# A change to a kernel

A Trainium2 kernel in raw Bass. Each change is traced through the code before it is run; then its result is given, and at the end why.

## The inputs

From the reference program:

~~~python
D_MODEL = 2048
BATCH = 1
SEQ = 256
DEPTH = 1
CHUNK = 64
EPS = 1e-6
S5_GROUPS = 32
S5_GROUP_DIM = 16
S5_WIDTH = S5_GROUPS * S5_GROUP_DIM
S5_STATE = 64
S5_DT_MIN = 1e-3
S5_DT_MAX = 1e-1
HG_HEADS = 6
HG_DK = 128
HG_DV = 128
HG_KEY_WIDTH = HG_HEADS * HG_DK
HG_WIDTH = HG_HEADS * HG_DV
ML_HEADS = 4
ML_DH = 192
ML_WIDTH = ML_HEADS * ML_DH
ML_CONV = 4
MIX_WIDTH = S5_WIDTH + HG_WIDTH + ML_WIDTH
N_BRANCH = 3
FFN_DIM = 5632
FFN_CONV = 3
IN_WIDTHS = (S5_WIDTH,
             HG_KEY_WIDTH, HG_KEY_WIDTH,
             HG_WIDTH, HG_WIDTH,
             ML_WIDTH, ML_WIDTH, ML_WIDTH,
             ML_HEADS, ML_HEADS,
             N_BRANCH * D_MODEL)
IN_TOTAL = 12040
_first_inputs = first_inputs
_narrow_inputs = first_inputs
Q_BLOCK = 128
D_PLE = 256
POOL_WIDTH = D_MODEL // 2
POOL_WINDOWS = (2, 4, 8, 16)
POOL_GROUPS = len(POOL_WINDOWS)
POOL_GROUP_WIDTH = POOL_WIDTH // POOL_GROUPS
V_HEAD = 128
MLA_HEADS = (D_MODEL // 2) // V_HEAD
QK_NOPE = 128
def setup_inputs(seed=0):
    out = dict(first_inputs(seed))
    for name, value in second_inputs(seed + 1).items():
        if name != "x":
            out[name + "_2"] = value
    return out
def setup_inputs(seed=0):
    import zlib
    import numpy as np
    out = dict(_drawn_inputs(seed))
    spreads = {}
    factors = {'mix_norm_gain_2': 8.0,
     'pool_scale_2': 7.062,
     'q_lat_gain_2': 8.0,
     'kv_lat_gain_2': 8.0,
     'w_uq_2': 4.839,
     'w_ukv_2': 3.541,
     'q_norm_gain_2': 8.0,
     'k_norm_gain_2': 8.0,
     'ffn_norm_gain_2': 8.0,
     'expert_u_2': 2.759,
     'ple_norm_gain_2': 64.0,
     'p_2': 3.546,
     'w_ple_gate_2': 5.296,
     'w_ple_proj_2': 3.546}
    for name, (base, spread) in spreads.items():
        noise = np.random.default_rng([zlib.crc32(name.encode()), seed]).standard_normal(out[name].shape)
        drawn = base * np.exp(spread * noise) if base else spread * noise
        out[name] = __import__('jax').numpy.asarray(drawn.astype(out[name].dtype))
    for name, factor in factors.items():
        out[name] = (out[name] * factor).astype(out[name].dtype)
    return out
~~~

## The kernel

This version passes the check below. Parts that the changes do not touch are left out, as marked.

~~~python
from contextlib import ExitStack
import numpy as np
import concourse.bass as bass
from concourse import mybir
F32 = mybir.dt.float32
F32R = mybir.dt.float32r
I32 = mybir.dt.int32
U32 = mybir.dt.uint32
ALU = mybir.AluOpType
ACT = mybir.ActivationFunctionType
AX = mybir.AxisListType
P = 128
T = 256
D = 2048
KD = D // P
EPS = 1e-6
SLOTS = 2
# ... lines 18 to 20 left out
HG = 6
MH, MD = 4, 192
FT = 44
# ... lines 24 to 26 left out
NK = 128
# ... lines 28 to 32 left out
ROUND = 1.5 * 2 ** 23
GATES_1 = 16
# ... lines 35 to 44 stand in the diff
                  ("v", 1), ("v2", 5), ("o", 6), ("if", 1), ("ga", GATES_1 - LATE), ("ga2", LATE), ("qk", 2), ("gb", 16), ("merge", 32),
                  ("wout", 16), ("up", 2 * FT), ("down", FT), ("in2", 17), ("uq", 2), ("uqr", 1),
                  ("pool", 1), ("ukn", 2), ("ukv", 2), ("wout2", 16), ("pq", 16), ("subk", 1),
                  ("eu", NK), ("ev", NK), ("pp", 2), ("pg", 16)):
    PANELS[_name] = _n
    _n += _k
NPANELS = _n
def _runs():
    names, runs = list(PANELS) + [None], []
    for a, b in zip(names, names[1:]):
        first, end, split = PANELS[a], NPANELS if b is None else PANELS[b], a in SPLIT
# ... lines 56 to 60 left out
ML_FIRST, ML_HEADS, ML_PER_HEAD, ML_ALL = 2, 7, 3, 19 + GATES_1
def ml_panel(j):
    return PANELS["cx"] + j if j < ML_FIRST else PANELS["cx2"] + j - ML_FIRST
SPLIT = ("v2", "o", "if", "ga", "ga2", "gb", "merge", "wout", "up", "down", "in2", "wout2", "pq", "eu", "ev", "pg")
# ... lines 65 to 87 left out
CC = {}
_n = 0
for _name, _k in (("ident", P), ("ones", P), ("iota", P), ("invfreq", 1), ("perm", 64), ("lane", 1), ("pick", 7)):
    CC[_name] = _n
    _n += _k
NCONST = _n
# ... lines 94 to 101 left out
OUT = {}
# ... lines 103 to 105 left out
    OUT[_name] = _n
# ... lines 107 to 114 left out
class Count:
    def __init__(self, eng, sem):
        self.eng, self.sem, self.base, self.i, self.per, self.k = eng, sem, 0, None, 0, 0
    def value(self):
        return self.base + self.k if self.i is None else self.i * self.per + (self.base + self.k)
    def mark(self, ins):
        ins.then_inc(self.sem, 1)
        self.k += 1
    def link(self, ins):
        self.mark(ins)
        self.eng.wait_ge(self.sem, self.value())
    def enter(self, i, per):
        self.base, self.k, self.i, self.per = self.base + self.k, 0, i, per
    def leave(self, times):
        assert self.k == self.per, (self.k, self.per)
        self.base, self.k, self.i = self.base + times * self.per, 0, None
def two_blocks_kernel(nc, xT, stream, params, consts, mixc, pT, pos, outT):
    ctx = ExitStack()
    with ctx:
# ... lines 134 to 139 left out
        con = sb("con", [P, NCONST])
# ... lines 141 to 143 left out
        with nc.sbuf_tensor("parked", [P, 8192], F32) as parked:
# ... lines 145 to 149 left out
        def within(name, at, n, dt):
            with nc.sbuf_tensor("below_" + name, [P, at], F32), nc.sbuf_tensor(name, [P, n], dt) as a:
                pass
            return a
# ... lines 154 to 157 left out
        alo = within("alo", AT2 + 8192, KD * T, F32R)
        with nc.sbuf_tensor("mhl", [P, 2 * KD * T], F32R) as mhl:
# ... lines 160 to 165 stand in the diff
        ps = ctx.enter_context(nc.psum_tensor("ps", [P, 8, BANK], F32))
        gates = nc.dram_tensor("gates", (NK * P * T, 1), F32, kind="Internal").ap()
# ... lines 168 to 176 left out
        def nx(n=KD):
            return area2(12288, n * T)
# ... lines 179 to 194 left out
        ZU, ZQ, ZF, ZI, ZG, ZC, ZV, ZO, ZIF, ZGA, ZGB = 0, 4, 10, 16, 22, 28, 34, 40, 46, 47, 63
# ... lines 196 to 201 left out
        hk = zt(ZF, HG)
        hcum = area(W1, HG * T)
        hds = [area(W1 + 1536, 8 * T), zt(ZGA + 6, 8)]
# ... lines 205 to 222 left out
            return ylo_all[:, k * T:(k + n) * T]
        hn1 = zt(ZGB, KD)
# ... lines 225 to 231 stand in the diff
        sq_final = area2(AT2, KD * T)
        sq_attn = area2(AT2, KD * T)
# ... lines 234 to 237 left out
        posi = area2(at2 + 14336 + 5 * T, T, 64).bitcast(I32)
# ... lines 239 to 249 left out
        A = area3(0, NK * T)
# ... lines 251 to 274 left out
        par_in, con_in, mix_in, pos_in, p_in, out_st = (sem(s) for s in ("par_in", "con_in", "mix_in", "pos_in", "p_in", "out_st"))
# ... lines 276 to 284 left out
        tile_hi, tile_lo = sem("tile_hi"), sem("tile_lo")
# ... lines 286 to 289 left out
        panel_done = sem("panel_done")
        evac_done = sem("evac_done")
# ... lines 292 to 294 left out
        S = {k: sem(k) for k in (
            "s5_dt", "s5_mi", "s5_ma", "s5_bcopied", "s5_angle", "s5_sin", "s5_bu", "s5_state", "s5_y",
            "s5_pre", "s5_gelu", "s5_glu", "s5_sig", "ya_done",
            "hg_lbx", "hg_lbe", "hg_sig", "hg_silu", "hg_f", "hg_ln", "hg_exp", "hg_decay", "hg_eq", "hg_ek",
            "hg_sc", "hg_masked", "hg_vt", "hg_vtc", "hg_o", "hg_oc", "hg_sq", "hg_ss", "hg_ms", "hg_rt",
            "yb_done", "ml_conv", "ml_ca", "ml_qk", "ml_qkc", "ml_ax", "ml_e", "ml_e1", "ml_ln", "ml_rows",
# ... lines 301 to 309 left out
        def turn(i, per, v):
            return v if i is None else i * per + v
        def wait_landed(eng, n, q, i=None, per=0):
            eng.wait_ge(landed[4 * (n % SLOTS) + q], turn(i, 16 * per // SLOTS, 16 * (n // SLOTS + 1)))
        def high_quarter(act, n, g, i=None, per=0):
            s, before = split_index(n), split_before(n)
            wait_landed(act, n, g, i, per)
            if before is not None and g < 3:
                act.wait_ge(quarter_used, turn(i, 3 * per, 3 * (s - 1) + g + 1))
            elif before is not None:
                act.wait_ge(panel_done, turn(i, per, before + 1))
            act.activation(quarters(whi, g), quarters(ring[:, n % SLOTS, :], g), ACT.Copy).then_inc(w_hi, 1)
        def high_parts(act, n, i=None, per=0):
            for g in range(4):
                high_quarter(act, n, g, i, per)
        def rests(eng, n, i=None, per=0):
            first, done = (0, w_lo_pool) if eng is nc.gpsimd else (1, w_lo_dve)
            for g in (first, first + 2):
                eng.wait_ge(w_hi, turn(i, 4 * per, 4 * split_index(n) + g + 1))
                eng.tensor_tensor(quarters(wlo, g), quarters(ring[:, n % SLOTS, :], g), quarters(whi, g).bitcast(F32),
                                  ALU.subtract).then_inc(done, 1)
        def rests_all(eng, n, i=None, per=0):
            for g in range(4):
                eng.wait_ge(w_hi, turn(i, 4 * per, 4 * split_index(n) + g + 1))
                eng.tensor_tensor(quarters(wlo, g), quarters(ring[:, n % SLOTS, :], g), quarters(whi, g).bitcast(F32),
                                  ALU.subtract).then_inc((w_lo_pool, w_lo_dve)[g % 2], 1)
        def rests_three(pool, n):
            for g in range(3):
                pool.wait_ge(w_hi, 4 * split_index(n) + g + 1)
                if g == 1:
                    pool.wait_ge(w_lo_dve, 2 * split_index(n))
                pool.tensor_tensor(quarters(wlo, g), quarters(ring[:, n % SLOTS, :], g), quarters(whi, g).bitcast(F32),
                                   ALU.subtract).then_inc((w_lo_pool, w_lo_dve)[g % 2], 1)
# ... lines 343 to 347 left out
        def rests_loop(eng, n, count):
            turns = count // 4 if count >= 8 else 0
            if turns:
                with eng.Fori(0, turns) as i:
                    for j in range(4):
                        rests(eng, n + j, i, 4)
            for j in range(4 * turns, count):
                rests(eng, n + j)
        def parts_of(name):
            return {"merged": (mhi, mlo), "y": (ahi, alo)}.get(name, (xhi, xlo))
        def x_high(act, name, q, src, i=None):
            c = slice(4 * q * T, 4 * (q + 1) * T) if i is None else bass.ds(i * (4 * T), 4 * T)
            act.activation(parts_of(name)[0][:, c], src[:, c], ACT.Copy).then_inc(x_hi, 1)
        def tile(m, i):
            return slice(m * T, (m + 1) * T) if i is None else bass.ds(i * (4 * T) + m * T, T)
# ... lines 363 to 375 left out
        def fold(eng, r, sq, q, ready=True):
            if ready:
                eng.wait_ge(rms_sq, 4 * r + q + 1)
            done = folded_dve if eng is nc.vector else folded_pool
            c, first = slice(4 * q * T, 4 * (q + 1) * T), sq[:, 0:4 * T]
            eng.tensor_tensor(first, first, sq[:, c], ALU.add).then_inc(done, 1)
            eng.wait_ge(done, FOLD[r] + q)
        def rest_one(eng, n, g):
            eng.wait_ge(w_hi, 4 * split_index(n) + g + 1)
            eng.tensor_tensor(quarters(wlo, g), quarters(ring[:, n % SLOTS, :], g), quarters(whi, g).bitcast(F32),
                              ALU.subtract).then_inc((w_lo_pool, w_lo_dve)[g % 2], 1)
        def x_rest(eng, name, src, q):
            c = slice(4 * q * T, 4 * (q + 1) * T)
            hi, lo = parts_of(name)
# ... lines 390 to 394 left out
        def _(sp):
# ... lines 396 to 415 left out
            for first, end, split in RUNS:
                first, end = first + SLOTS, min(end + SLOTS, NPANELS)
                turns = (end - first) // 2 if end - first >= 4 else 0
# ... lines 419 to 430 left out
        def _(pe):
# ... lines 432 to 455 left out
            def project_split(n, p, name, i=None, pern=4, perp=4, x=(xhi, xlo), tiles=None, middle=None):
                if i is not None or p >= 4:
                    pe.wait_ge(evac_done, turn(i, perp, p - 3))
                for g in range(4):
                    quarter_ready(n, g, i, pern)
                    if name:
                        pe.wait_ge((x_lo_pool, x_lo_dve)[g % 2], XQ[name] // 2 + g // 2 + 1)
                    for k in range(4 * g, 4 * g + 4):
                        t = slice(k * T, (k + 1) * T)
                        if tiles:
                            pe.wait_ge(t_lo, TILES[tiles] + k + 1)
                        mm = products(ps[:, p % 4, 0:T], k, x[0][:, t], x[1][:, t], k == 0, k == KD - 1)
                    mm.then_inc(quarter_used if g < 3 else panel_done, 1)
                    if middle and g == 1:
                        middle()
# ... lines 471 to 480 left out
            def split_loop(n, p, count, name=None, tiles=None, middle=None):
                done = 1 if name or tiles else 0
                if done:
                    project_split(n, p, name, tiles=tiles, middle=middle)
                turns = (count - done) // 4
                if turns:
                    with pe.Fori(0, turns) as i:
                        for j in range(done, done + 4):
                            project_split(n + j, p + j, None, i)
                for j in range(done + 4 * turns, count):
                    project_split(n + j, p + j, None)
            def project_loop(n, p, count, src, first=None):
                done = 4 if p == 0 else 0
                turns = (count - done) // 4
# ... lines 495 to 503 left out
            def square_quarter(r, sq, tiles, q, bank=4, i=None):
                pe.wait_ge(rms_sq, turn(i, 1, 4 * r + q + 1))
# ... lines 506 to 519 left out
            def split_residual(n, p, name, r, sq):
                x = parts_of(name)
                for j in range(4):
                    project_split(n + j, p + j, name if j == 0 else None, x=x)
# ... lines 524 to 537 stand in the diff
                        mm.then_inc(quarter_used if g < 3 else panel_done, 1)
                one(0, first=True)
                turns = (count - 2) // 4
                with pe.Fori(0, turns) as i:
                    for k in range(1, 5):
                        one(k, i)
                for k in range(1 + 4 * turns, count):
                    one(k, end=(k == count - 1))
# ... lines 546 to 559 left out
            pe.wait_ge(panel_done, PANELS["s5"])
            pe.sem_inc(panel_done, 1)
            def s5_inputs(g):
                pe.wait_ge(evac_done, g + 1)
                if g:
                    pe.wait_ge(S["s5_pre"], g)
                for j in range(4):
                    rows = slice(32 * j, 32 * j + 32)
# ... lines 568 to 725 left out
            def merge(m, i=None):
# ... lines 727 to 730 left out
                if m >= 2:
                    pe.wait_ge(S["branch_read"], m - 1 if i is None else i * 4 + (m - 1))
                for g in range(4):
# ... lines 734 to 738 left out
                    mm.then_inc(quarter_used if g < 3 else panel_done, 1)
# ... lines 740 to 743 left out
                    merge(m, i)
            split_residual(PANELS["wout"], OUT["wout"], "merged", 1, nx())
# ... lines 746 to 761 stand in the diff
            split_loop(PANELS["in2"] + 14, OUT["in2"] + 14, 3)
            o = 0
            def small(n, blocks, src, m=P, width=P, last=False):
# ... lines 765 to 775 left out
                if last:
                    pe.wait_ge(S["at_q"], o)
                    pe.sem_inc(panel_done, 1)
            def values(c):
# ... lines 780 to 791 left out
                pe.sem_inc(panel_done, 1)
# ... lines 793 to 883 left out
            def half_panel(j, g):
# ... lines 885 to 890 left out
                first = j // HALF * HALF
# ... lines 892 to 898 left out
                mm.then_inc(quarter_used if g < 3 else panel_done, 1)
# ... lines 900 to 917 left out
            for b in range(2):
                if b:
                    pe.wait_ge(S["pk_sc"], 4)
                for c in range(16):
                    if c % 4 == 0 and b == 0:
                        pe.wait_ge(evac_done, OUT["eu"])
# ... lines 924 to 927 left out
            mm.then_inc(panel_done, 1)
            split_loop(PANELS["eu"], OUT["eu"], NARROW, "eu")
# ... lines 930 to 937 stand in the diff
                n = PANELS["pp"] + half
                arrive(n)
# ... lines 940 to 947 left out
                mm.then_inc(panel_done, 1)
            pe.wait_ge(S["pp_ev"], 4)
            project_split(PANELS["pg"], OUT["pg"], None, tiles="ple")
# ... lines 951 to 954 left out
        def _(dve):
            step = Count(dve, dve_step)
            evac = Count(dve, evac_done)
            L = step.link
            N = {}
            def tell(name, ins):
                if name not in N:
                    N[name] = Count(dve, S[name])
                N[name].link(ins)
            def tt(out, a, b, op):
                return dve.tensor_tensor(out, a, b, op)
            def ts(out, a, s1, s2, op0, op1=None):
                return dve.tensor_scalar(out, a, s1, s2, op0) if op1 is None else dve.tensor_scalar(out, a, s1, s2, op0, op1)
# ... lines 968 to 986 left out
            def reduce_angle(ang, turns):
                L(ts(turns, ang, 1 / TWO_PI, ROUND, ALU.mult, ALU.add))
                L(ts(turns, turns, ROUND, None, ALU.subtract))
                for part in (PI_A, PI_B, PI_C):
                    L(stt(ang, turns, -part, ang, ALU.mult, ALU.add))
                return ts(ang, ang, 3.1415925, -3.1415925, ALU.min, ALU.max)
# ... lines 993 to 1122 left out
            def decayed_queries(h):
                dve.wait_ge(S["hg_decay"], h + 1)
                q = zt(ZQ + h).unsqueeze(1).to_broadcast([P, 4, T])
                for half, out in enumerate(heqs[h % 2]):
# ... lines 1127 to 1139 stand in the diff
                    L(tt(hmk.rearrange("p (l t) -> p l t", t=BANK), ps[:, 4 + 2 * b:6 + 2 * b, :],
                         mc("hgmask", 8 * P).rearrange("p (l t) -> p l t", t=BANK), ALU.mult))
                    tell("hg_masked", dve.tensor_reduce(hms[:, b * P:(b + 1) * P], hmk.rearrange("p (l t) -> p t l", t=P),
                                                        AX.X, ALU.add))
                dve.wait_ge(S["hg_sc"], 3 * h + 3)
                tell("hg_masked", dve.tensor_copy(hms[:, T:3 * P], ps[:, 4, 0:P]))
# ... lines 1146 to 1152 stand in the diff
                x, w = zt(ZC + k), mca[:, k * T:(k + 1) * T]
                dve.wait_ge(evac_done, ZC + k + 1)
# ... lines 1155 to 1169 left out
            dve.wait_ge(evac_done, ZIF + 1)
# ... lines 1171 to 1223 left out
            def merge(m, i=None):
                v = (lambda c, per: c if i is None else i * per + c)
                gate = (lambda k: zt(k + m) if i is None else z[:, bass.ds(i * (4 * T) + (k + m) * T, T)])
# ... lines 1227 to 1257 left out
            dve.wait_ge(evac_done, OUT["wout"])
# ... lines 1259 to 1265 left out
            def ffn_pair(u, i=None):
                for half, f in ((0, fa), (1, fb)):
# ... lines 1268 to 1272 left out
                    dve.wait_ge(panel_done, turn(i, 4, PANELS["up"] + 2 * u + half + 1))
# ... lines 1274 to 1276 left out
                    L(stt(f[:, 1:T], fx[:, 0:T - 1], w(1), f[:, 1:T], ALU.mult, ALU.add))
                    evac.link(stt(f[:, 2:T], fx[:, 0:T - 2], w(0), f[:, 2:T], ALU.mult, ALU.add))
# ... lines 1279 to 1286 stand in the diff
                for u in range(2, 4):
# ... lines 1288 to 1294 stand in the diff
                for b in range(8):
                    c = slice(b * BANK, (b + 1) * BANK)
                    dve.wait_ge(S["row_turned"], 8 * r + b + 1)
                    tell("res_done", tt(res[:, c], src[:, c], ps[:, b, :], ALU.add))
# ... lines 1299 to 1313 stand in the diff
                    for k in range(1, 5):
                        tile_rest(k, src, before, i)
                        rests(dve, n + k, i, 4)
                    tile_c.leave(turns)
                for k in range(1 + 4 * turns, count):
# ... lines 1319 to 1352 stand in the diff
            project2(14)
            normalise(5, z2t(12, 4), z2t(12, 4), "kv_lat", 4, 5, lambda: project2(15))
            project2(16)
# ... lines 1356 to 1379 left out
            for c in range(8):
                if c < 7:
                    dve.wait_ge(S["po_y"], c + 1)
                else:
                    dve.wait_ge(panel_done, PANELS["pool"] + 1)
# ... lines 1385 to 1479 left out
            eu = PANELS["eu"] + 1
# ... lines 1481 to 1529 left out
            for n in range(eu, PANELS["eu"] + OWN + 1):
                rest_last(dve, n)
            dve.wait_ge(w_lo_pool, 2 * split_index(PANELS["eu"] + OWN + 1))
# ... lines 1533 to 1556 stand in the diff
                for k in range(1, 9):
                    gate(k + 1, i)
                    tile_rest(k, A, FT, i, 8)
# ... lines 1560 to 1577 left out
            def gate(j, i=None):
                if 1 < j < KD - 1:
                    rests(dve, PANELS["pg"] + j + 1, i, 4)
                dve.wait_ge(panel_done, turn(i, 4, PANELS["pg"] + j + 1))
                if j >= 2:
                    dve.wait_ge(S["gate_act"], turn(i, 4, j - 1))
                evac.link(tt(gx[j % 2], ps[:, j % 4, 0:T], rstd[:], ALU.mult))
            def finish(j, i=None):
                dve.wait_ge(S["gate_act"], turn(i, 4, j + 1))
# ... lines 1587 to 1606 left out
        def _(act):
            step = Count(act, act_step)
            evac = Count(act, evac_done)
            sq_c, rt_c = Count(act, rms_sq), Count(act, rms_rt)
            N = {}
            def tell(name, ins):
                if name not in N:
                    N[name] = Count(act, S[name])
                N[name].link(ins)
            def fn(out, x, f, **kw):
                return act.activation(out, x, f, **kw)
            def squares(src, dst, tiles, ready=None):
                for q in range(4):
                    if ready:
                        ready(q)
                    c = slice(q * tiles // 4 * T, (q + 1) * tiles // 4 * T)
                    sq_c.link(fn(dst[:, c], src[:, c], ACT.Square))
# ... lines 1624 to 1626 left out
            def high_and_squares(n, p, name, sq):
                with act.Fori(0, 4) as i:
                    sq_c.enter(i, 1)
                    for j in range(4):
                        high_parts(act, n + j, i, 4)
                        act.wait_ge(evac_done, i * 4 + (p + j + 1))
# ... lines 1633 to 1636 left out
            def high_loop(n, count):
                if count >= 4:
                    with act.Fori(0, count // 4) as i:
                        for j in range(4):
                            high_parts(act, n + j, i, 4)
                for j in range(count // 4 * 4, count):
                    high_parts(act, n + j)
            def accumulation_high(n, count, src, before, gated=None):
                def tile(k, i=None):
                    act.wait_ge(panel_done, turn(i, 4, n + k - 1))
                    if gated is not None:
# ... lines 1648 to 1654 stand in the diff
                        tile(k, i)
                        high_parts(act, n + k, i, 4)
                for k in range(1 + 4 * turns, count):
                    tile(k)
                    high_parts(act, n + k)
            def rows_out(n, rows):
                act.wait_ge(panel_done, n)
                for b in range(4, 8):
                    tell("row_act", fn(rows[:, b * BANK:(b + 1) * BANK], ps[:, b, :], ACT.Copy))
            def read_outputs(n, p, count, dst, at):
                turns = 0 if count < 8 else (count - 1) // 4 if is_split(n) else count // 4
                if turns:
                    with act.Fori(0, turns) as i:
                        evac.enter(i, 4)
                        for j in range(4):
                            if is_split(n):
                                high_parts(act, n + j + 1, i, 4)
                            act.wait_ge(panel_done, i * 4 + (n + j + 1))
                            evac.link(fn(dst[:, bass.ds(i * (4 * T) + (at + j) * T, T)], ps[:, (p + j) % 4, 0:T], ACT.Copy))
                        evac.leave(turns)
                for j in range(4 * turns, count):
                    if is_split(n) and j < count - 1:
                        high_parts(act, n + j + 1)
                    act.wait_ge(panel_done, n + j + 1)
                    evac.link(fn(dst[:, (at + j) * T:(at + j + 1) * T], ps[:, (p + j) % 4, 0:T], ACT.Copy))
            def read_ahead(n, p, count):
                for j in range(count):
                    if split_after(n + j) <= n + j + 2:
                        high_parts(act, split_after(n + j))
                    act.wait_ge(panel_done, n + j + 1)
# ... lines 1685 to 1688 left out
            squares(res, hn1, KD, lambda q: act.wait_ge(x_in[q], 16))
# ... lines 1690 to 1706 left out
            for m in range(4):
                if m < 3:
                    act.wait_ge(S["s5_glu"], m + 1)
                else:
                    act.wait_ge(panel_done, PANELS["glu"] + 1)
# ... lines 1712 to 1720 left out
            def decay(h):
                act.wait_ge(S["hg_exp"], h + 1)
                tell("hg_decay", fn(hds[h % 2], hds[h % 2], ACT.Exp))
# ... lines 1724 to 1726 left out
            def values(h):
                act.wait_ge(S["hg_vt"], h + 1)
                if h >= 2:
                    act.wait_ge(S["hg_o"], h - 1)
                tell("hg_vtc", fn(hvts[h % 2], ps[:, 6, 0:T], ACT.Copy))
# ... lines 1732 to 1742 stand in the diff
            tell("hg_sq", fn(zt(ZF, HG), yt(4, HG), ACT.Square))
            read_ahead(ml_panel(j), ZC + j, 3)
# ... lines 1745 to 1795 left out
            for k, n in Y_PARTS:
                fn(yhi(k, n), yt(k, n), ACT.Copy).then_inc(y_hi, 1)
            def gate(m, i=None):
                high_parts(act, PANELS["merge"] + 2 * m + 1, i, 8)
                act.wait_ge(panel_done, turn(i, 8, PANELS["merge"] + 2 * m + 1))
                if m >= 2:
                    act.wait_ge(S["branch_read"], m - 1 if i is None else i * 4 + (m - 1))
                evac.link(fn(mg[3 + m % 2], ps[:, (OUT["gc"] + m) % 4, 0:T], ACT.Sigmoid))
                high_parts(act, PANELS["merge"] + 2 * m + 2, i, 8)
# ... lines 1805 to 1818 left out
            def ffn_pair(u, i=None):
# ... lines 1820 to 1822 left out
                    root(1)
                act.wait_ge(evac_done, turn(i, 4, OUT["up"] + 2 * u + 1))
# ... lines 1825 to 1830 stand in the diff
                    ffn_pair(u, i)
                N["ff_silu"].leave(FT // 2 - 1)
            act.wait_ge(S["ff_out"], FT)
# ... lines 1834 to 1836 left out
            for m in range(KD):
                if m % 2 == 0:
                    act.wait_ge(S["res_done"], m // 2 + 1)
# ... lines 1840 to 1853 stand in the diff
            act.wait_ge(evac_done, OUT["in2"] + 8)
            squares(z2t(12, 4), sq[:, 4 * T:8 * T], 4)
            high_loop(PANELS["in2"] + 11, 2)
# ... lines 1857 to 1860 left out
            act.wait_ge(S["rp_angle"], 1)
            step.link(fn(cos, ang, ACT.Sin, scale=0.5))
            tell("rp_sin", fn(sin, ang, ACT.Sin))
            act.wait_ge(evac_done, OUT["in2"] + 9)
            tell("at_sq", fn(vkr, z2t(16)[0:64, :], ACT.Square))
            def take(o):
# ... lines 1867 to 1872 left out
                rows = 64 if 8 <= o < 16 else P
# ... lines 1874 to 1908 left out
            for j in range(HALF, KD):
                high_parts(act, PANELS["wout2"] + j + 1)
                act.wait_ge(evac_done, OUT["wout2"] + j + 1)
# ... lines 1912 to 1925 left out
            for g in range(8):
                if g < 7:
                    act.wait_ge(S["pk_s"], g + 1)
                else:
                    act.wait_ge(panel_done, PANELS["subk"] + 1)
                tell("pk_sc", fn(s12[:, g * BANK:(g + 1) * BANK], ps[:, 4 + g % 4, :], ACT.Copy))
            def experts(e, count):
                with act.Fori(0, count // 4) as i:
                    evac.enter(i, 4)
                    for j in range(4):
                        high_parts(act, PANELS["eu"] + e + j + 1, i, 4)
                        act.wait_ge(panel_done, i * 4 + (PANELS["eu"] + e + j + 1))
                        evac.link(fn(A[:, bass.ds(i * (4 * T) + (e + j) * T, T)], ps[:, j, 0:T], ACT.Gelu_apprx_tanh))
                    evac.leave(count // 4)
            experts(0, 24)
            act.wait_ge(S["pk_g"], 1)
# ... lines 1942 to 1955 stand in the diff
            def projected(b):
                if b % 4 < 3:
                    act.wait_ge(S["pp_out"], b // 4 * 3 + b % 4 + 1)
                else:
                    act.wait_ge(panel_done, PANELS["pp"] + b // 4 + 1)
# ... lines 1961 to 1973 left out
            def embed(m, i=None):
                if 1 < m < KD - 1:
                    high_parts(act, PANELS["pg"] + m + 1, i, 4)
                act.wait_ge(evac_done, turn(i, 4, OUT["pg"] + m + 1))
                if m >= 4:
                    act.wait_ge(S["out_ready"], turn(i, 4, m - 3))
# ... lines 1980 to 1990 left out
        def _(pool):
            def rests_alone(n, count):
                turns = count // 4 if count >= 8 else 0
                if turns:
                    with pool.Fori(0, turns) as i:
                        for j in range(4):
                            rests_all(pool, n + j, i, 4)
                for j in range(4 * turns, count):
# ... lines 1999 to 2016 stand in the diff
            rests_all(pool, PANELS["gb"])
            for k in range(1, GATES_SHARED + 1):
# ... lines 2019 to 2023 left out
            pool.dma_start(res[:], xT).then_inc(x_back, 16)
# ... lines 2025 to 2036 left out
            pool.dma_start(posi, pos).then_inc(pos_in, 16)
            pool.memset(zeros, 0.0).then_inc(S["zero_set"], 1)
            pool.wait_ge(S["zero_set"], 1)
            with pool.Fori(0, 16) as i:
                for j in range(4):
                    rests(pool, PANELS["up"] + 1 + j, i, 4)
# ... lines 2043 to 2051 stand in the diff
            for j in range(HALF + 1):
                rests_all(pool, PANELS["wout2"] + j)
# ... lines 2054 to 2059 left out
            pool.wait_ge(evac_done, OUT["wout2"] + KD)
            pool.dma_start(outT, res[:]).then_inc(res_parked, 16)
# ... lines 2062 to 2080 left out
            pool.wait_ge(panel_done, PANELS["ev"])
            pool.wait_ge(res_parked, 16)
            pool.dma_start(res2, outT).then_inc(res_back, 16)
            pool.wait_ge(w_lo_pool, 2 * split_index(PANELS["ev"] + 1))
            with pool.Fori(0, NK // 8 - 1) as i:
                for q in range(2):
                    for j in range(4):
                        rests(pool, PANELS["ev"] + 1 + 4 * q + j, i, 8)
                    pool.wait_ge(S["gated"], turn(i, 8, 4 * q + 4))
                    gate_load(q + 2, i)
            pool.wait_ge(panel_done, PANELS["ev"] + NK - 8)
# ... lines 2092 to 2108 left out
def _layout(i):
# ... lines 2110 to 2185 left out
    for name, src in (("mix", "mix_norm"), ("ffn", "ffn_norm"), ("final", "final_norm"), ("mix2", "mix_norm_gain_2"),
                      ("ffn2", "ffn_norm_gain_2"), ("ple", "ple_norm_gain_2"), ("s5_d", "s5_d"), ("b_glu", "s5_b_glu"),
                      ("hg_lb", "hg_lower_bounds"), ("hg_norm", "hg_norm"), ("conv_b", "ml_conv_b"), ("ml_norm", "ml_norm"),
                      ("pool_scale", "pool_scale_2"), ("q_lat", "q_lat_gain_2"), ("kv_lat", "kv_lat_gain_2")):
# ... lines 2190 to 2199 left out
    for name, src in (("qn", "q_norm_gain_2"), ("kn", "k_norm_gain_2")):
        col(name + "_n", a[src][:P].reshape(P, 1))
        col(name + "_r", a[src][P:].reshape(64, 1))
    con = np.zeros((P, NCONST), f32)
# ... lines 2204 to 2206 left out
    con[:64, CC["invfreq"]] = np.tile(f32(10000.0) ** (-np.arange(0, 64, 2, dtype=f32) / f32(64)), 2)
# ... lines 2208 to 2244 left out
~~~

## The check

Each version is built for the chip and then run in the instruction-level simulator with its race detector on. The run must end, and the outputs must be finite and agree with the reference within bounds. A version can fail by a data race, a semaphore race, a deadlock, NaN or inf, wrong values, a read of memory that it has not written, or a refusal by the build. The simulator fills memory that was never written with NaN and refuses most reads of bytes that still belong to an earlier tile. The race detector takes semaphore waits and drains, with what follows from them, as order. Queue order serves between TensorE's matmuls and transposes, except in the row-tile case below; on another engine it does not order a compute instruction's write after an earlier compute instruction's read, whatever the distance. It also counts as data races, when nothing orders them, two engines on one PSUM bank and 32-partition quadrant, reads included; two matmuls from different row tiles of one tiling mode into one bank and quadrant; and two Pool instructions in which different Q7 cores both read or both write the same 16 partitions, the cores being counted from each operand's start partition. A wait on an engine's compute instruction covers its earlier compute instructions. Most reads of SBUF or PSUM bytes last written under another tensor's name are refused, padding included.

## Change 1, to the kernel above

~~~diff
--- before.py
+++ after.py
@@ -35,10 +35,10 @@
 LATE = 10
 GATES_SHARED = 11
 GATES_HEAD = 2
-OWN = 32
+OWN = 29
 HALF = 8
 IN2 = (*range(8, 17), *range(8))
-NARROW = OWN + 4
+NARROW = OWN + 3
 PANELS = {}
 _n = 0
 for _name, _k in (("u", 4), ("s5", 1), ("q", 6), ("f", 6), ("i", 6), ("og", 6), ("cx", 2), ("glu", 1), ("cx2", 4),
@@ -160,6 +160,8 @@
             mhi, mlo = (mhl[:, k * KD * T:(k + 1) * KD * T] for k in range(2))
         yhi_most, yhi_last = within("yhi_most", 32 * T, 15 * T, F32R), within("yhi_last", W1 + 6 * T, T, F32R)
         ylo_all = within("ylo_all", Y0, KD * T, F32R)
+        first_down, first_ev = ([first[:, k * T:(k + 1) * T] for k in range(2)]
+                                for first in (within("first_down", 12288, 2 * T, F32R), within("first_ev", NK * T, 2 * T, F32R)))
         arena2 = sb("arena2", [P, ARENA2])
         res = sb("res", [P, KD * T])
         thi, tlo = ([xhi[:, k * T:(k + 1) * T] for k in (a, a + 1)] for a in (0, 14))
@@ -225,7 +227,7 @@
         mg = [area(W1 + k * T, T) for k in range(6)]
         gff = area2(0, FT * T)
         fa, fb = (area2((FT + k) * T, T) for k in range(2))
-        fsilu = ps[:, 5, 0:T]
+        fsilu = ps[:, 7, 0:T]
         rows1 = area2(0, 2 * D)
         at2 = AT2
         ahi = mhi
@@ -524,14 +526,18 @@
                 with pe.Fori(0, 3) as i:
                     for j in range(4, 8):
                         project_split(n + j, p + j, None, i, x=x)
-            def accumulate_all(n, count, tiles_before):
+            def accumulate_all(n, count, tiles_before, p_end, first_tile, last_read):
                 def one(k, i=None, first=False, end=False):
                     pe.wait_ge(tile_lo, turn(i, 4, tiles_before + k + 1))
                     for g in range(4):
                         quarter_ready(n + k, g, i, 4)
+                        if first:
+                            pe.wait_ge(evac_done, next(p for p in range(p_end - 4, p_end) if p % 4 == g) + 1)
+                            if g == 3:
+                                last_read()
                         w = slice(g * BANK, (g + 1) * BANK)
                         for b in range(2):
-                            hi, lo = (a[k % 2][:, b * P:(b + 1) * P] for a in (thi, tlo))
+                            hi, lo = (a[:, b * P:(b + 1) * P] for a in (first_tile if first else (thi[k % 2], tlo[k % 2])))
                             pe.matmul(ps[:, 4 * b + g, :], hi, whi[:, w], start=first, stop=False)
                             pe.matmul(ps[:, 4 * b + g, :], hi, wlo[:, w], start=False, stop=False)
                             mm = pe.matmul(ps[:, 4 * b + g, :], lo, whi[:, w], start=False, stop=end)
@@ -746,16 +752,15 @@
             project_split(PANELS["up"], OUT["up"], None, tiles="ffn")
             project_split(PANELS["up"] + 1, OUT["up"] + 1, None, middle=lambda: folded_sums(1, nx()))
             split_loop(PANELS["up"] + 2, OUT["up"] + 2, 2 * FT - 2)
-            pe.wait_ge(S["ff_out"], FT)
-            pe.wait_ge(evac_done, OUT["in2"])
-            accumulate_all(PANELS["down"], FT, 0)
+            accumulate_all(PANELS["down"], FT, 0, OUT["in2"], first_down, lambda: pe.wait_ge(S["ff_out"], FT))
             turn_sums(0, rows1)
             pe.wait_ge(S["res_done"], OUT["in2"] % 4 + 1)
             project_split(PANELS["in2"], OUT["in2"], None, tiles="mix2")
             project_split(PANELS["in2"] + 1, OUT["in2"] + 1, None)
+            project_split(PANELS["in2"] + 2, OUT["in2"] + 2, None)
             folded_sums(2, sq_final)
             folded_sums(3, nx(), 5)
-            split_loop(PANELS["in2"] + 2, OUT["in2"] + 2, 9)
+            split_loop(PANELS["in2"] + 3, OUT["in2"] + 3, 8)
             sum_squares(4, sq, 4)
             split_loop(PANELS["in2"] + 11, OUT["in2"] + 11, 3)
             sum_squares(5, sq[:, 4 * T:8 * T], 4, 5)
@@ -930,8 +935,7 @@
             with pe.Fori(0, (NK - NARROW) // 4) as i:
                 for j in range(NARROW, NARROW + 4):
                     project_wide(PANELS["eu"] + j, OUT["eu"] + j, i)
-            pe.wait_ge(evac_done, OUT["pg"])
-            accumulate_all(PANELS["ev"], NK, FT)
+            accumulate_all(PANELS["ev"], NK, FT, OUT["pg"], first_ev, lambda: None)
             turn_sums(1, rows2)
             pe.wait_ge(p_in, 16)
             for half in range(2):
@@ -1127,13 +1131,13 @@
                     d = hds[h % 2][:, half * 4 * T:(half + 1) * 4 * T]
                     ins = tt(out.rearrange("p (l t) -> p l t", t=T), d.rearrange("p (l t) -> p l t", t=T), q, ALU.mult)
                     tell("hg_eq", ins) if half else L(ins)
+                d = hds[h % 2].rearrange("p (l t) -> p l t", t=T)
+                tell("hg_ek", tt(d, d, hk[:, h * T:(h + 1) * T].unsqueeze(1).to_broadcast([P, 8, T]), ALU.mult))
             decays(0)
             decayed_queries(0)
             decays(1)
             for h in range(HG):
                 n = ml_panel(ML_HEADS + ML_PER_HEAD * h)
-                if h + 1 < HG:
-                    decayed_queries(h + 1)
                 rest_last(dve, n)
                 for b in range(2):
                     dve.wait_ge(S["hg_sc"], 3 * h + b + 1)
@@ -1146,7 +1150,11 @@
                 rest_last(dve, n + 1)
                 if h + 2 < HG:
                     decays(h + 2)
+                if h == 0:
+                    decayed_queries(1)
                 rest_last(dve, n + 2)
+                if h + 2 < HG:
+                    decayed_queries(h + 2)
                 dve.wait_ge(S["hg_o"], h + 1)
                 tell("hg_oc", dve.tensor_copy(yt(4 + h), ps[:, 5, 0:T]))
             for k in range(6):
@@ -1279,8 +1287,15 @@
                 dve.wait_ge(S["ff_silu"], turn(i, 2, u + 1))
                 out = gff[:, u * T:(u + 1) * T] if i is None else gff[:, bass.ds(i * (2 * T) + u * T, T)]
                 tell("ff_out", tt(out, fsilu, fb, ALU.mult))
+            tile_c = Count(dve, tile_lo)
+            def tile_rest(k, src, before, i=None, per=4, buffers=None):
+                dve.wait_ge(tile_hi, turn(i, per, before + k + 1))
+                c = src[:, k * T:(k + 1) * T] if i is None else src[:, bass.ds(i * (per * T) + k * T, T)]
+                hi, lo = buffers or (thi[k % 2], tlo[k % 2])
+                tile_c.mark(tt(lo, c, hi.bitcast(F32), ALU.subtract))
             for u in range(2):
                 ffn_pair(u)
+            tile_rest(0, gff, 0, buffers=first_down)
             with dve.Fori(0, FT // 2 - 1) as i:
                 for c, per in ((step, 12), (evac, 4), (N["ff_out"], 2)):
                     c.enter(i, per)
@@ -1288,7 +1303,7 @@
                     ffn_pair(u, i)
                 for c in (step, evac, N["ff_out"]):
                     c.leave(FT // 2 - 1)
-            def add_all(n, src, r, rows, name):
+            def add_all(n, src, r, rows, name, between=None):
                 dve.wait_ge(panel_done, n)
                 for b in range(4):
                     tell("row_dve", dve.tensor_copy(rows[:, b * BANK:(b + 1) * BANK], ps[:, b, :]))
@@ -1299,15 +1314,11 @@
                     if b:
                         for m in (2 * b - 2, 2 * b - 1):
                             tile_low(dve, name, m)
+                    if between:
+                        between(b)
                 for m in (KD - 2, KD - 1):
                     tile_low(dve, name, m)
-            tile_c = Count(dve, tile_lo)
-            def tile_rest(k, src, before, i=None, per=4):
-                dve.wait_ge(tile_hi, turn(i, per, before + k + 1))
-                c = src[:, k * T:(k + 1) * T] if i is None else src[:, bass.ds(i * (per * T) + k * T, T)]
-                tile_c.mark(tt(tlo[k % 2], c, thi[k % 2].bitcast(F32), ALU.subtract))
             def accumulation_rests(n, count, src, before):
-                tile_rest(0, src, before)
                 turns = (count - 1) // 4
                 with dve.Fori(0, turns) as i:
                     tile_c.enter(i, 4)
@@ -1319,34 +1330,43 @@
                     tile_rest(k, src, before)
                     rests(dve, n + k)
             accumulation_rests(PANELS["down"], FT, gff, 0)
-            add_all(PANELS["down"] + FT, res, 0, rows1, "mix2")
-            rests(dve, PANELS["in2"])
-            rests(dve, PANELS["in2"] + 1)
-            for q in range(1, 4):
-                fold(dve, 3, nx(), q)
+            def first_rests(b):
+                if b in (2, 4):
+                    rest_one(dve, PANELS["in2"], b - 1)
+            add_all(PANELS["down"] + FT, res, 0, rows1, "mix2", first_rests)
+            n = PANELS["in2"]
+            rests(dve, n + 1)
+            fold(dve, 3, nx(), 1)
+            rest_one(dve, n + 2, 1)
+            fold(dve, 3, nx(), 2)
+            fold(dve, 3, nx(), 3)
+            rest_one(dve, n + 2, 3)
+            rest_one(dve, n + 3, 1)
             dve.wait_ge(rms_ss, 4)
             r1, r12 = rr[:, 0:T], rr[:, T:2 * T]
             rms_c["ms"].link(ts(r1, ps[:, 5, 0:T], 1.0 / D, EPS, ALU.mult, ALU.add))
             L(ts(rstd[:], r1, EPS, None, ALU.mult))
             rms_c["ms"].link(stt(r12, ps[:, 4, 0:T], 1.0 / D, rstd[:], ALU.mult, ALU.add))
-            rests(dve, PANELS["in2"] + 2)
+            rest_one(dve, PANELS["in2"] + 3, 3)
             dve.wait_ge(rms_rt, 4)
             L(dve.reciprocal(rr, rr))
             evac.base, evac.k = OUT["in2"], 0
             ang, krg, cos, sin, kro = rope
-            dve.wait_ge(pos_in, 16)
-            L(dve.tensor_copy(ang, posi))
-            L(ts(ang, ang, con[0:64, CC["invfreq"]:CC["invfreq"] + 1], None, ALU.mult))
-            tell("rp_angle", reduce_angle(ang, krg))
             def project2(j):
-                if 2 <= j < 16:
+                if 3 <= j < 16:
                     rests(dve, PANELS["in2"] + j + 1)
                 dve.wait_ge(panel_done, PANELS["in2"] + j + 1)
                 evac.link(tt(z2t(IN2[j]), ps[:, (OUT["in2"] + j) % 4, 0:T], r12, ALU.mult))
                 if j < KD:
                     c = slice(j * T, (j + 1) * T)
                     step.mark(stt(res[:, c], res[:, c], pc("final", j), r1, ALU.mult, ALU.mult))
-            for j in range(12):
+            for j in range(6):
+                project2(j)
+            dve.wait_ge(pos_in, 16)
+            L(dve.tensor_copy(ang, posi))
+            L(ts(ang, ang, con[0:64, CC["invfreq"]:CC["invfreq"] + 1], None, ALU.mult))
+            tell("rp_angle", reduce_angle(ang, krg))
+            for j in range(6, 12):
                 project2(j)
             normalise(4, z2t(8, 4), z2t(8, 4), "q_lat", 4, 4, lambda: project2(12))
             project2(13)
@@ -1533,24 +1553,30 @@
             for j in range(OWN + 1, NARROW + 1):
                 rests_all(dve, PANELS["eu"] + j)
             evac.base, evac.k = OUT["eu"] + NARROW, 0
-            with dve.Fori(0, (NK - NARROW) // 4) as i:
+            def expert(j, i=None):
+                rests_all(dve, PANELS["eu"] + j + 1, i, 4)
+                dve.wait_ge(panel_done, turn(i, 4, PANELS["eu"] + j + 1))
+                c = A[:, j * T:(j + 1) * T] if i is None else A[:, bass.ds(i * (4 * T) + j * T, T)]
+                evac.link(dve.tensor_reduce(c, ps[:, j % 4, :].rearrange("p (a t) -> p t a", a=2), AX.X, ALU.add))
+            turns = (NK - NARROW) // 4 - 1
+            with dve.Fori(0, turns) as i:
                 evac.enter(i, 4)
                 for j in range(NARROW, NARROW + 4):
-                    rests_all(dve, PANELS["eu"] + j + 1, i, 4)
-                    dve.wait_ge(panel_done, turn(i, 4, PANELS["eu"] + j + 1))
-                    evac.link(dve.tensor_reduce(A[:, bass.ds(i * (4 * T) + j * T, T)],
-                                                ps[:, j % 4, :].rearrange("p (a t) -> p t a", a=2), AX.X, ALU.add))
-                evac.leave((NK - NARROW) // 4)
-            dve.wait_ge(S["ex_act"], NK - NARROW)
+                    expert(j, i)
+                evac.leave(turns)
             N["gated"] = Count(dve, S["gated"])
             def gate(k, i=None):
                 if k % 4 == 0:
                     dve.wait_ge(gates_in[k // 4 % 2], turn(i, 16, 16 * (k // 8 + 1)))
                 c = A[:, k * T:(k + 1) * T] if i is None else A[:, bass.ds(i * (8 * T) + k * T, T)]
                 tell("gated", tt(c, c, gate_ring[k // 4 % 2][:, k % 4 * T:(k % 4 + 1) * T], ALU.mult))
-            for k in range(2):
-                gate(k)
-            tile_rest(0, A, FT)
+            for j in range(NK - 4, NK):
+                expert(j)
+                if j == NK - 3:
+                    for k in range(2):
+                        gate(k)
+                    tile_rest(0, A, FT, buffers=first_ev)
+            dve.wait_ge(S["ex_act"], NK - NARROW)
             with dve.Fori(0, NK // 8 - 1) as i:
                 tile_c.enter(i, 8)
                 N["gated"].enter(i, 8)
@@ -1648,7 +1674,6 @@
                         act.wait_ge(gated, turn(i, 4, k + 1))
                     c = src[:, k * T:(k + 1) * T] if i is None else src[:, bass.ds(i * (4 * T) + k * T, T)]
                     fn(thi[k % 2], c, ACT.Copy).then_inc(tile_hi, 1)
-                tile(0)
                 turns = (count - 1) // 4
                 with act.Fori(0, turns) as i:
                     for k in range(1, 5):
@@ -1732,11 +1757,13 @@
             values(0)
             for h in range(HG):
                 j = ML_HEADS + ML_PER_HEAD * h
-                if h + 1 < HG:
-                    decay(h + 1)
+                if h == 0:
+                    decay(1)
                 read_ahead(ml_panel(j), ZC + j, 2)
                 if h + 1 < HG:
                     values(h + 1)
+                if h + 2 < HG:
+                    decay(h + 2)
                 read_ahead(ml_panel(j + 2), ZC + j + 2, 1)
             j = ML_HEADS + ML_PER_HEAD * HG
             act.wait_ge(S["hg_oc"], HG)
@@ -1825,6 +1852,8 @@
                 tell("ff_silu", fn(fsilu, fa, ACT.Silu))
             for u in range(2):
                 ffn_pair(u)
+            act.wait_ge(S["ff_out"], 1)
+            fn(first_down[0], gff[:, 0:T], ACT.Copy).then_inc(tile_hi, 1)
             with act.Fori(0, FT // 2 - 1) as i:
                 N["ff_silu"].enter(i, 2)
                 for u in range(2, 4):
@@ -1840,14 +1869,19 @@
                 tile_high(act, "mix2", m)
                 c = slice(m * T, (m + 1) * T)
                 (sq_c if m % 4 == 3 else step).link(fn(sq_final[:, c], res[:, c], ACT.Square, scale=pc("final", m)))
-            squares(res, nx(), KD)
-            high_parts(act, PANELS["in2"] + 1)
-            high_parts(act, PANELS["in2"] + 2)
+                if 11 <= m < 14:
+                    high_quarter(act, PANELS["in2"] + 1, m - 11)
+            high_quarter(act, PANELS["in2"] + 1, 3)
+            for q in range(4):
+                c = slice(4 * q * T, 4 * (q + 1) * T)
+                sq_c.link(fn(nx()[:, c], res[:, c], ACT.Square))
+                high_quarter(act, PANELS["in2"] + 2, q)
+            high_parts(act, PANELS["in2"] + 3)
             act.wait_ge(rms_ms, 4)
             fn(rr, rr, ACT.Sqrt).then_inc(rms_rt, 2)
             rt_c.k += 2
             ang, _, cos, sin, _ = rope
-            high_loop(PANELS["in2"] + 3, 7)
+            high_loop(PANELS["in2"] + 4, 6)
             act.wait_ge(evac_done, OUT["in2"] + 4)
             squares(z2t(8, 4), sq[:, 0:4 * T], 4)
             high_parts(act, PANELS["in2"] + 10)
@@ -1942,14 +1976,22 @@
             tell("pk_e", fn(cval, cval, ACT.Exp))
             experts(24, NARROW - 24)
             N["ex_act"] = Count(act, S["ex_act"])
-            with act.Fori(0, (NK - NARROW) // 4) as i:
+            def expert(j, i=None):
+                high_parts(act, PANELS["eu"] + j + 1, i, 4)
+                act.wait_ge(evac_done, turn(i, 4, OUT["eu"] + j + 1))
+                c = A[:, j * T:(j + 1) * T] if i is None else A[:, bass.ds(i * (4 * T) + j * T, T)]
+                tell("ex_act", fn(c, c, ACT.Gelu_apprx_tanh))
+            turns = (NK - NARROW) // 4 - 1
+            with act.Fori(0, turns) as i:
                 N["ex_act"].enter(i, 4)
                 for j in range(NARROW, NARROW + 4):
-                    high_parts(act, PANELS["eu"] + j + 1, i, 4)
-                    act.wait_ge(evac_done, turn(i, 4, OUT["eu"] + j + 1))
-                    c = A[:, bass.ds(i * (4 * T) + j * T, T)]
-                    tell("ex_act", fn(c, c, ACT.Gelu_apprx_tanh))
-                N["ex_act"].leave((NK - NARROW) // 4)
+                    expert(j, i)
+                N["ex_act"].leave(turns)
+            for j in range(NK - 4, NK):
+                expert(j)
+                if j == NK - 3:
+                    act.wait_ge(S["gated"], 1)
+                    fn(first_ev[0], A[:, 0:T], ACT.Copy).then_inc(tile_hi, 1)
             evac.base, evac.k = OUT["pg"], 0
             accumulation_high(PANELS["ev"], NK, A, FT, S["gated"])
             rows_out(PANELS["ev"] + NK, rows2)
@@ -1999,18 +2041,9 @@
                     rests_all(pool, n + j)
             for q in range(4):
                 x_rest(pool, "hn", hn1, q)
-            ek = Count(pool, S["hg_ek"])
-            def decayed_keys(h):
-                pool.wait_ge(S["hg_eq"], h + 1)
-                d = hds[h % 2].rearrange("p (l t) -> p l t", t=T)
-                ek.link(pool.tensor_tensor(d, d, hk[:, h * T:(h + 1) * T].unsqueeze(1).to_broadcast([P, 8, T]), ALU.mult))
-            decayed_keys(0)
             for h in range(HG):
                 n = ml_panel(ML_HEADS + ML_PER_HEAD * h)
-                rests_three(pool, n)
-                if h + 1 < HG:
-                    decayed_keys(h + 1)
-                for k in range(1, ML_PER_HEAD):
+                for k in range(ML_PER_HEAD):
                     rests_three(pool, n + k)
             pool.wait_ge(w_lo_dve, 2 * split_index(PANELS["ga2"]))
             rests_alone(PANELS["ga2"], LATE)
@@ -2043,9 +2076,11 @@
                 pool.dma_start(gate_rows[:, bass.ds(i * D, D)], zeros).then_inc(zeroed, 16)
             rests_loop(pool, PANELS["up"] + 65, 3 * FT - 64)
             pool.wait_ge(zeroed, 256)
-            for q in range(1, 4):
+            for q in (1, 2):
                 fold(pool, 2, sq_final, q)
-            rests_loop(pool, PANELS["in2"] + 1, 16)
+            rests(pool, PANELS["in2"] + 1)
+            fold(pool, 2, sq_final, 3)
+            rests_loop(pool, PANELS["in2"] + 2, 15)
             pool.wait_ge(S["at_ms"], 2)
             x_rest(pool, "y", y2, 0)
             pool.wait_ge(w_lo_dve, 2 * split_index(PANELS["wout2"]))
~~~

### Trace

1. Hunks in order.
 - Constants: `OWN` 32→29, `NARROW` 36→32.
 - New overlays `first_down` (12288, 2T) and `first_ev` (NK*T, 2T). `fsilu` moves from bank 5 to bank 7.
 - `accumulate_all`: a per-quarter wait on `evac_done`, `last_read` at g=3, and first tile operands from the overlays.
 - PE: panel in2+2 goes before `folded_sums(2)`/`(3)`; `split_loop` becomes in2+3, count 8.
 - PE at ev: the whole `evac_done` wait is dropped.
 - DVE: the `hg_ek` product joins `decayed_queries`, whose calls move within the head loop.
 - DVE: `tile_rest(0)` goes after ffn pair 1; `add_all` gets a `between` hook; rests and folds of in2..in2+3 are reordered; the rope angle goes after `project2(5)`.
 - DVE/ACT: the last four experts are peeled, with gates 0 and 1 and ev's first tile inside.
 - ACT: `tile(0)` is dropped, `decay(h+2)` comes after `values(h+1)`, and highs of in2+1 and in2+2 are interleaved with squares.
 - Pool: `decayed_keys` is removed; fold 3 goes after `rests(in2+1)`.

2. Constants. NK-NARROW = 96, so 24 groups: a loop of 23 covers j=32..123 and the peeled part covers 124..127. `experts(24, 8)` divides by 4. `split_loop(eu, 32)` does 1 + 7*4 + 3 = 32. Bank j%4 starts at 0 for j=32. DVE takes both halves for `range(30, 33)`, and its loop starts with panel eu+33. Pool's share up to OWN is in left-out lines, but `rests_three` has no loop argument, so a count of 29 needs no divisibility there.

3. gff ends at 11264 and fa, fb at 11776, so among the FFN's buffers columns 12288..12799 meet only `nx()`. PE reads `nx()` in `folded_sums(1, nx())`, and the pairs use the statistic from it. ACT writes `first_down[0]` after `act.wait_ge(S["ff_out"], 1)`, which follows that statistic. DVE reads it after tile_hi ≥ 1 and writes `first_down[1]`; PE waits tile_lo ≥ 1. Both halves are written under their own name. `nx()` is next written in full by ACT squares under arena2, after the down panels. `zeros` has its address left out.

4. Can PE write a PSUM bank still in use at down panel 0? g=0 writes banks 0 and 4, g=1 banks 1 and 5, g=2 banks 2 and 6, g=3 banks 3 and 7. Bank g was last evacuated by the one p among the last four with p%4==g, and that count is awaited. Bank 7 holds `fsilu`; its last reader is the DVE product counted by ff_out, and `last_read()` waits FT before g=3. With `fsilu` in bank 5 this would collide at g=1; the move closes it.

5. Tile counts. ACT gives one tile_hi early and 43 in the loop, so 44 = FT. ev's first tile waits FT+1. thi[1] is written at k=1 after panel_done ≥ n, so all up panels have read xhi. thi[0] comes at k=2, later still. `tile_c.enter` folds the early mark into base. ACT's `wait_ge(S["ff_out"], FT)` still precedes the reads of gff from k=1.

6. Keys on DVE. The in-place product needs both query products finished: half 0 uses `L(ins)`, half 1 `tell("hg_eq", ins)`, and both wait. S["hg_ek"] has one incrementer, since Pool's is gone. hk reached Pool only through DVE's hg_eq, so DVE's own waits already cover its writer.
 Queries run 0, then 1 and 2 in h=0, then 3, 4, 5. Call h+2 overwrites heqs[h%2] after hg_sc ≥ 3h+3, when head h's scores are complete.

7. Can the late `decay(h+2)` lock? At h=0 DVE waits hg_decay ≥ 3 before its hg_oc copy. ACT reaches decay(2) after `read_ahead` of n, n+1 and `values(1)`, which needs hg_vt ≥ 2. DVE has already issued the rests of n, n+1 and n+2, and keys 1 are complete. Withheld meanwhile is hg_oc(0), needed by the next bank 5 products, head 1's scores. PE's exact order there is left out; a cycle would need vt(1) behind head 1's scores, but those wait for vt(1)'s copy. Later h are the same shifted, and values(2) needs hg_o ≥ 1 besides its hg_vt. No cycle.

8. in2 on ACT. At m=11 `high_quarter(in2+1, 0)` waits for in2's quarter 0, which needs tiles 0..3, all turned and lowered. m=12 needs tiles 4..7 and the DVE quarter 1 rest, issued at b=2. m=13 needs tiles 8..11; DVE lowers 10, 11 at b=6, from highs already issued. After m=15, quarter 3 waits for panel in2 whole: tiles 14, 15 are high, and rest 3 came at b=4. PE's `turn_sums` precedes in2 and awaits none of these ACT highs.

9. in2+1..in2+3. Pool: folds 1, 2 need m=7 and m=11, then `rests(in2+1)`, fold 3 (m=15), then in2+2 onward, 15 panels to in2+16. `rests_loop(up+65, 68)` ended at up+132 = in2, so none is missed.
 DVE: in2+1 both; fold 1; in2+2 g=1; folds 2, 3; in2+2 g=3; in2+3 g=1; then rms_ss. ACT interleaves square q with high q of in2+2. Fold 3 needs square 3, issued before high 3, and high 2 needs only in2+1's quarter 2. in2+3's high g=1 needs in2+2's quarter 1, whose rest is done. PE then reaches `folded_sums` without any statistic.
 After ms, DVE does in2+3 g=3. `project2(3)` starts with in2+4, and ACT's `high_loop(in2+4, 6)` reaches in2+9 as before.

10. PSUM for in2+2: `evac_done` ≥ OUT+2-3 is met by the up evacuations. Its bank's `res` addition was completed before DVE's lowering of tile 15, which in2's last quarter awaited. PE's loop of 8 panels covers in2+3..in2+10. in2+4 waits evac OUT+1 from `project2(0)`, which precedes any need for in2+4.

11. Rope. `pos_in` is awaited before the copy, and the angle steps use `L`. ACT wants rp_angle only after its evac OUT+8 wait and the highs of 11, 12. DVE issues it after project2(5), before 6..15, and needs nothing from ACT for it. No cycle.

12. Peeled experts. DVE gates A tiles 0 and 1 before the `ex_act` wait. Who orders ACT's Gelu there? PE's panels wait evac_done p-3, ACT made those evacuations of 0..31, and DVE waits panel_done for eu+NK-3: a transitive order. ACT waits gated ≥ 1 after expert(NK-3); DVE's gate follows its own evacuation NK-3 and needs only `gates_in`. Pool's first gate loads precede its `wait_ge(panel_done, PANELS["ev"])`, as the printed stretch from that wait to the loop has none; their own waits are left out. DVE's tile_rest waits tile_hi 45, given by ACT without needing expert NK-2.
 The remaining gates touch tiles ≥ 2. Tile 124..127 Gelus are covered by ex_act ≥ 96 before the loop.

13. PSUM at ev panel 0: banks 0..3 by the matching evac; banks 4..7 had earlier DVE readers (covered by any of these evac waits) and ACT readers (covered by tile_lo through tile_hi). `first_ev` starts just past A. Whether something live shares columns 32768..33279 rests on left-out addresses; the overlay lies outside A itself.

14. Weighing. No printed line yields a race, cycle or miscount. The riskiest new access is PE's early start into banks 4..7 at down panel 0, closed by `fsilu = ps[:, 7, 0:T]` with the FT wait before g=3. Residual doubt lies in the placement of `first_ev` and the unseen gate loads. Forecast: the version passes.

Verdict before the run: it passes the check (chance of passing: 81 in 100).

### Result

The version passed the check. It also gave the right result on a Trainium2 chip.

## Why change 1 passed

A near version deadlocked:

~~~text
DeadlockException: Deadlock detected!
simulate(): machine quiescent with 44 timeline(s) still parked — deadlock:
  core 0 I-14033: parked on SemWait { wait: SyncWait { sync_type: semaphore, id: 130, ant_name: Some("tile_hi"), wait_mode: sem_ge_imm, wait_value: Some(45), wait_reg: None }, receive_overhead_ns: 7 }
  core 0 I-17971: parked on SemWait { wait: SyncWait { sync_type: semaphore, id: 141, ant_name: Some("evac_done"), wait_mode: sem_ge_imm, wait_value: Some(375), wait_reg: None }, receive_overhead_ns: 8 }
[cut]
~~~

From that version to this one:

~~~diff
--- before.py
+++ after.py
@@ -1990,5 +1990,5 @@
             for j in range(NK - 4, NK):
                 expert(j)
-                if j == NK - 2:
+                if j == NK - 3:
                     act.wait_ge(S["gated"], 1)
                     fn(first_ev[0], A[:, 0:T], ACT.Copy).then_inc(tile_hi, 1)
~~~

The tightest spot is the interleaving of the peeled experts. After `expert(NK - 3)` DVE runs gates 0 and 1, then `tile_rest(0, A, FT, buffers=first_ev)`. That waits tile_hi for FT + 0 + 1 = 45, before DVE has issued `expert(NK - 2)`. ACT must therefore supply increment 45 without needing a later evacuation.

In the passing version `if j == NK - 3:` on ACT does this. ACT's `expert(NK - 3)` waits for evac_done `OUT["eu"] + 126`, which DVE's `expert(NK - 3)` gives before its gates. `act.wait_ge(S["gated"], 1)` is met by gate 0, and the copy into `first_ev[0]` raises tile_hi to 45.

The near version has `if j == NK - 2:` on ACT. Its `expert(NK - 2)` first waits for evac_done `OUT["eu"] + 127`. DVE gives that only behind its tile_hi wait, so neither can move. The message shows both ends: tile_hi parked at 45 and evac_done at 375. It names no engines, so the pairing with DVE and ACT is likely; 375 fits if `OUT["eu"]` is 248, a value not printed. The deciding rule comes from the code: each in-order stream waits on an increment placed behind the other's wait.

The trace in hindsight. The forecast was right. Step 12 decided it: "ACT waits gated ≥ 1 after expert(NK-3)", with tile_hi 45 given "without needing expert NK-2", exactly the placement that the near version breaks. Steps 3 and 13 rested on left-out addresses, step 7 on PE's unprinted order of head products, step 8 on the unprinted body of `turn_sums`, and step 12 on the unprinted `project_wide` and first gate loads. The simulator pass settles the doubts about overlaying `first_ev`, the gate loads and the head-loop order for the checker; the chip run gave the right result too.

To carry over. When work is hoisted between peeled iterations on two engines, list each engine's waits in issue order and check that the producer's copy needs no increment that the consumer issues only after waiting for that copy.
